# A change to a kernel

A Trainium2 kernel in raw Bass. Each change is traced through the code before it is run; then its result is given, and at the end why.

## The inputs

From the reference program:

~~~python
D_MODEL = 1024
BATCH = 1
SEQ = 512
DEPTH = 2
GRID_W = 64
CTX_LEN = 256
NORM_EPS = 1e-6
SSM_HEADS = 16
SSM_HEAD_DIM = 64
SSM_INNER = SSM_HEADS * SSM_HEAD_DIM
SSM_STATE = 128
SSM_GROUPS = 2
SSM_GN = SSM_GROUPS * SSM_STATE
SSM_XBC = SSM_INNER + 2 * SSM_GN
SSM_PROJ = SSM_INNER + SSM_XBC + 2 * SSM_HEADS
SSM_CONV_W = 5
SSD_CHUNK = 128
DT_MIN = 0.001
DT_MAX = 0.1
NA_HEADS = 16
NA_HEAD_DIM = 64
NA_INNER = NA_HEADS * NA_HEAD_DIM
NA_ROWS = 8
NA_COLS = 16
AB_PROJ = SSM_PROJ + 3 * NA_INNER
AB_OUT = SSM_INNER + NA_INNER
GQA_HEADS = 16
GQA_KV_HEADS = 4
GQA_HEAD_DIM = 64
GQA_Q = GQA_HEADS * GQA_HEAD_DIM
GQA_KV = GQA_KV_HEADS * GQA_HEAD_DIM
GQA_PROJ = GQA_Q + 2 * GQA_KV
Q_BLOCK = 128
ROPE_THETA = 10000.0
N_EXPERTS = 32
N_GROUPS = 8
EXPERTS_PER_GROUP = N_EXPERTS // N_GROUPS
TOP_K = 2
D_EXPERT = 512
MOE_BLOCK = 128
kernel_name = "hybrid_ssd_natten_gqa_moe_prefix_dit"
~~~

The reference program's inputs, by name, type and shape:

~~~text
x: float32 [1, 512, 1024]
c: float32 [1, 1024]
ctx: float32 [1, 256, 1024]
c_ctx: float32 [1024]
w_mod: float32 [2, 1024, 6144]
b_mod: float32 [2, 6144]
norm1_g: float32 [2, 1024]
norm2_g: float32 [2, 1024]
final_g: float32 [1024]
ab_w_in: float32 [1, 1024, 5664]
ab_w_out: float32 [1, 2048, 1024]
ssm_conv_w: float32 [1, 5, 1536]
ssm_conv_b: float32 [1, 1536]
ssm_A_log: float32 [1, 2, 16]
ssm_dt_bias: float32 [1, 2, 16]
ssm_D: float32 [1, 16]
ssm_norm_g: float32 [1, 1024]
na_rpb: float32 [1, 16, 15, 31]
gqa_w_in: float32 [1, 1024, 1536]
gqa_w_out: float32 [1, 1024, 1024]
gqa_q_norm: float32 [1, 64]
gqa_k_norm: float32 [1, 64]
router_w: float32 [1024, 32]
router_bias: float32 [32]
moe_w_gate: float32 [2, 32, 1024, 512]
moe_w_up: float32 [2, 32, 1024, 512]
moe_w_down: float32 [2, 32, 512, 1024]
~~~

## The kernel

This version passes the check below. Parts that the changes do not touch are left out, as marked.

~~~python
from contextlib import ExitStack, contextmanager
import concourse.bass as bass
from concourse import mybir
F32 = mybir.dt.float32
F32R = mybir.dt.float32r
BF16 = mybir.dt.bfloat16
I32 = mybir.dt.int32
ALU = mybir.AluOpType
ACT = mybir.ActivationFunctionType
AX = mybir.AxisListType
P = 128
D = 1024
KD = D // P
N_LAT, N_CTX = 512, 256
LT, CT = N_LAT // P, N_CTX // P
# ... lines 16 to 18 left out
HEADS, HD = 16, 64
XBC = 1536
O_Z, O_XBC, O_DT, O_Q, O_K, O_V = 0, 1024, 2560, 2592, 3616, 4640
GRID = 64
NEG = -1.0e30
NE, NG, EPG, DE = 32, 8, 4, 512
CAP = TOK
BLK = 128
MOD = 6 * D
# ... lines 28 to 31 left out
C_EPS = C_IOTA + NE
# ... lines 33 to 40 left out
class Chain:
    def __init__(self, eng, sem):
        self.eng, self.sem, self.n = eng, sem, 0
    def __call__(self, ins):
        ins.then_inc(self.sem, 1)
        self.n += 1
        self.eng.wait_ge(self.sem, self.n)
class Kernel:
    def __init__(self, nc, ctx, io):
        self.nc, self.ctx, self.io = nc, ctx, io
        self.n_sems, self.stage_sems, self.old_sems = 0, [], []
        self.passed = nc.alloc_semaphore("loop_wait_passed")
        self.base = (nc.sbuf_base + 31) // 32 * 32
        self.at = 0
        def region(name, n):
            self.at += n
            return ctx.enter_context(nc.sbuf_tensor(name, [P, n], F32))[:, :]
        self.h = region("stream", NT * D).rearrange("p (t d) -> p t d", t=NT)
# ... lines 59 to 64 stand in the diff
        self.negb = region("negb", TOK)
        self.identb = region("identb", P // 2)
        self.misc_at = self.at
        self.misc = region("misc", MISC)
        self.ps = ctx.enter_context(nc.psum_tensor("ps", [P, 8, 512], F32))
        c = self.const
        self.ident = c[:, C_IDENT:C_IDENT + P]
        self.ones = c[:, C_ONES:C_ONES + P]
        self.eps = c[:, C_EPS:C_EPS + 1]
        self.xT = self.xt_r.rearrange("p (k t) -> p k t", k=KD)
# ... lines 75 to 77 left out
        self.rows = dram("rows", (TOK, D), F32).ap()
        self.slots = dram("slots", (NE * CAP, 2), I32).ap()
        self.pairs = dram("pairs", (2 * TOK, D), F32).ap()
    def overlay(self, name, start, n, dtype=F32):
        return self.nc.alloc_sbuf_tensor_at(name, [P, n], dtype, offset=self.base + 4 * start)[:, :]
    def sem(self, name):
        self.n_sems += 1
        s = self.nc.alloc_semaphore(f"{name}_{self.n_sems}")
        self.stage_sems.append(s)
        return s
    @contextmanager
    def stage(self):
        if self.old_sems:
            self.nc.clear_and_free_semaphores(self.old_sems)
        self.old_sems, self.stage_sems = self.stage_sems, []
        with self.nc.Block() as block:
            yield block
    def mod_row(self, cond, layer, i):
        o = layer * MOD + i * D
        return self.mods[cond:cond + 1, o:o + D].to_broadcast([P, D])
def load_stage(k):
    nc, io = k.nc, k.io
# ... lines 100 to 103 left out
    with k.stage() as block:
# ... lines 105 to 118 left out
        def _(dve):
# ... lines 120 to 122 left out
            negb = k.negb.bitcast(BF16).rearrange("p (g t l) -> p g t l", g=2, t=NT)
# ... lines 124 to 126 left out
def modulation_stage(k):
    nc, io = k.nc, k.io
    cond_in, cond_T, cond_ready = k.sem("cond_in"), k.sem("cond_T"), k.sem("cond_ready")
    bias_in, prod_done, added, stored = k.sem("bmod_in"), k.sem("mod_prod"), k.sem("mod_added"), k.sem("mods_out")
    SLOTS, CH = 4, 512
    w_in = [k.sem(f"wmod_in{s}") for s in range(SLOTS)]
# ... lines 133 to 135 left out
    wring = k.rw[:, 0:SLOTS * KD * CH].rearrange("p (s k n) -> p s k n", s=SLOTS, k=KD)
    row = k.r23[0:2, :]
    with k.stage() as block:
        @block.sync
        def _(sp):
# ... lines 141 to 145 left out
            for j in range(n_chunks):
                layer, c0 = divmod(j * CH, MOD)
                if j >= SLOTS:
                    sp.wait_ge(prod_done, j - SLOTS + 1)
                sp.dma_start(wring[:, j % SLOTS],
                             io["w_mod"][layer, :, c0:c0 + CH].rearrange("(k p) n -> p k n", p=P))\
                    .then_inc(w_in[j % SLOTS], 16)
# ... lines 153 to 156 left out
        def _(act):
            act.wait_ge(cond_T, 1)
            act.activation(c_cols, k.ps[:, 7, 0:16], ACT.Silu).then_inc(cond_ready, 1)
        @block.tensor
        def _(pe):
            pe.wait_ge(cond_in, 32)
            pe.transpose(k.ps[:, 7, 0:16], c_rows, k.ident[0:16, 0:16]).then_inc(cond_T, 1)
            pe.wait_ge(cond_ready, 1)
            for j in range(n_chunks):
                pe.wait_ge(w_in[j % SLOTS], 16 * (j // SLOTS + 1))
                if j >= 4:
                    pe.wait_ge(added, j - 3)
                for kk in range(KD):
                    mm = pe.matmul(k.ps[0:2, j % 4, :], c_cols[:, kk:16:8], wring[:, j % SLOTS, kk, :],
                                   start=(kk == 0), stop=(kk == KD - 1))
                mm.then_inc(prod_done, 1)
        @block.vector
        def _(dve):
            dve.wait_ge(bias_in, 32)
            for j in range(n_chunks):
# ... lines 177 to 183 stand in the diff
    squared, root, rooted = k.sem("squared"), k.sem("root"), k.sem("rstd")
    rows_ready, gain_ready, chain = k.sem("rows_ready"), k.sem("gain_ready"), k.sem("norm_chain")
    turned, copied = k.sem("turned"), k.sem("turned_copied")
    stored = [k.sem(f"rows_stored{s}") for s in range(2)]
    nr = 2 if mod else 1
    gains = scratch[:, 0:nr * D].rearrange("p (c d) -> p c d", c=nr)
    shifts = scratch[:, 2 * D:4 * D].rearrange("p (c d) -> p c d", c=2)
    g = scratch[:, 4 * D:5 * D] if mod else gains[:, 0, :]
    xn = scratch[:, 5 * D:7 * D].rearrange("p (s d) -> p s d", s=2)
    junk = scratch[:, 7 * D:8 * D]
    stat = k.misc[:, 0:3 * NT].rearrange("p (a t) -> p a t", a=3)
    dst = rows_out if rows_out is not None else out
    with k.stage() as block:
        @block.sync
        def _(sp):
            sp.dma_start(g, g_row.to_broadcast([P, D])).then_inc(g_in, 16)
            if mod:
# ... lines 201 to 206 stand in the diff
                    sp.dma_start(dst[t * P:(t + 1) * P, :], xn[:, i % 2, :]).then_inc(stored[i % 2], 16)
                for s in range(2):
                    sp.wait_ge(stored[s], 16 * (T // 2))
        @block.scalar
        def _(act):
            link = Chain(act, squared)
            for i, t in enumerate(tiles):
                link(act.activation(junk, src(t), ACT.Square, accum_out=stat[:, 0, i:i + 1]))
            act.activation(stat[:, 1, 0:T], stat[:, 0, 0:T], ACT.Sqrt, bias=k.eps, scale=1.0 / D).then_inc(root, 1)
            if xT is not None:
                for i, t in enumerate(tiles):
                    act.wait_ge(turned, i + 1)
                    act.activation(xT[:, :, t * P:(t + 1) * P],
                                   k.ps[:, 2 * (i % 2):2 * (i % 2) + 2, :].rearrange("p a (b c) -> p (a b) c", c=P),
                                   ACT.Copy).then_inc(copied, 1)
        @block.vector
        def _(dve):
            link = Chain(dve, chain)
            dve.wait_ge(g_in, 16)
            if mod:
# ... lines 227 to 233 left out
            if mod:
                dve.wait_ge(gain_ready, 2)
            for i, t in enumerate(tiles):
                cond = (0 if t < LT else 1) if mod else 0
                if i >= 2:
                    if xT is not None:
                        dve.wait_ge(turned, i - 1)
                    if dst is not None:
                        dve.wait_ge(stored[i % 2], 16 * (i // 2))
                last = dve.scalar_tensor_tensor(out=xn[:, i % 2, :], in0=src(t), scalar=stat[:, 2, i:i + 1],
                                                in1=gains[:, cond, :], op0=ALU.mult, op1=ALU.mult)
                if mod:
                    link(last)
                    last = dve.tensor_tensor(xn[:, i % 2, :], xn[:, i % 2, :], shifts[:, cond, :], ALU.add)
                last.then_inc(rows_ready, 1)
        if xT is not None:
            @block.tensor
            def _(pe):
                for i in range(T):
# ... lines 253 to 258 left out
                    tr.then_inc(turned, 1)
def product_stage(k, name, chunks, ring, jobs, evacuate, extra=None):
    nc = k.nc
    R = len(ring)
    w_in = [k.sem(f"{name}_w_in{s}") for s in range(R)]
    prod = k.sem(f"{name}_prod")
# ... lines 265 to 269 left out
    def slot(c):
        kk, n = chunks[c].shape[1], chunks[c].shape[2]
        return ring[c % R][:, 0:kk * n].rearrange("p (k n) -> p k n", k=kk)
    with k.stage() as block:
        @block.sync
        def _(sp):
            n_extra = extra(sp, extra_in) if extra else 0
            for c, src in enumerate(chunks):
                if c >= R:
                    sp.wait_ge(prod, max(last_use[:c - R + 1]) + 1)
                sp.dma_start(slot(c), src).then_inc(w_in[c % R], 16)
        @block.tensor
        def _(pe):
            for j, (used, shape, operands, _) in enumerate(jobs):
                for c in used:
                    pe.wait_ge(w_in[c % R], 16 * (c // R + 1))
# ... lines 286 to 289 left out
                for i, (lhsT, rhs) in enumerate(pairs):
                    mm = pe.matmul(k.ps[0:shape[0], j % 8, 0:shape[1]], lhsT, rhs,
                                   start=(i == 0), stop=(i == len(pairs) - 1))
                mm.then_inc(prod, 1)
        def take(which, eng):
            link = Chain(eng, chain)
            for j, job in enumerate(jobs):
                if job[3] == which:
                    eng.wait_ge(prod, j + 1)
# ... lines 299 to 304 left out
        def _(dve):
            if extra:
                dve.wait_ge(extra_in, extra.count)
            take("v", dve)
def copy_out(which, eng, dst, src, scale=None):
    if which == "s":
        return eng.activation(dst, src, ACT.Copy, scale=1.0 if scale is None else scale)
# ... lines 312 to 323 left out
def token_major_jobs(k, chunk, n, tiles, jobs, dsts, dst_of, engine=None):
# ... lines 325 to 329 left out
def ssd_views(k):
# ... lines 331 to 334 left out
    at = 0
# ... lines 336 to 376 left out
def conv_stage(k, v):
    nc, io = k.nc, k.io
# ... lines 379 to 381 left out
    turned, copied = k.sem("xs_turned"), k.sem("xs_copied")
# ... lines 383 to 386 left out
    raw, conv = v["raw"], v["conv"]
# ... lines 388 to 392 left out
    with k.stage() as block:
# ... lines 394 to 411 left out
        def _(dve):
# ... lines 413 to 439 left out
            for c in range(12):
# ... lines 441 to 444 left out
                for w in range(1, 5):
                    last = dve.scalar_tensor_tensor(out=conv[:, c % 2, :], in0=raw[:, c, w:w + CONV_W],
# ... lines 447 to 467 left out
            for i in range(NT):
                dve.wait_ge(turned, i + 1)
                src = k.ps[:, 2 * (i % 2):2 * (i % 2) + 2, :].rearrange("p a n -> p (a n)")
# ... lines 471 to 487 left out
        def _(pe):
# ... lines 489 to 493 left out
            for d in range(2):
                for half, (t0, t1) in enumerate(((0, LT), (LT, NT))):
                    for t in range(t0, t1):
                        mm = pe.matmul(k.ps[0:16, 4 + 2 * d + half, (t - t0) * P:(t - t0 + 1) * P],
# ... lines 498 to 521 left out
def ssd_diagonal_stage(k, v):
# ... lines 523 to 525 left out
    yprod, y_ok, chain = k.sem("ydiag_prod"), k.sem("ydiag_taken"), k.sem("ydiag_chain")
    raw = v["raw"]
    rows = (v["rowf"], v["rowb"])
    negb = k.negb.bitcast(BF16).rearrange("p (g n) -> p g n", g=2)
# ... lines 530 to 534 left out
    with k.stage() as block:
        @block.tensor
        def _(pe):
            for g in range(2):
                for t in range(NT):
                    c = slice(latent_col(t), latent_col(t) + P)
                    mm = pe.matmul(k.ps[:, 2 * g + t // LT, (t % LT) * P:(t % LT + 1) * P], raw[:, 8 + g, c],
# ... lines 542 to 544 left out
            def broadcast(u):
# ... lines 546 to 548 left out
                for bank, (a, b) in enumerate(((0, 512), (512, TOK))):
                    out = k.ps[:, 2 * (u % 2) + bank, 0:b - a]
                    pe.matmul(out, v["sel"][0:16, h * P:(h + 1) * P], rows[d][:, a:b], start=True, stop=False)
                    mm = pe.matmul(out, k.identb.bitcast(BF16), negb[:, d, a:b], start=False, stop=True)
# ... lines 553 to 555 left out
            for h in range(HEADS):
# ... lines 557 to 563 left out
                for t in range(NT):
                    for d in range(2):
                        mm = pe.matmul(k.ps[:, 4 + h % 2, t * HD:(t + 1) * HD],
# ... lines 567 to 604 left out
def ssd_states_stage(k, v):
    nc = k.nc
    weighted, off_prod, st_prod = k.sem("x_weighted"), k.sem("yoff_prod"), k.sem("state_prod")
    state_ok, y_ok, chain = k.sem("state_ready"), k.sem("yoff_taken"), k.sem("state_chain")
    raw, S, xw, yo = v["raw"], v["state"], v["xw"], v["yo"]
# ... lines 610 to 619 left out
    with k.stage() as block:
        @block.tensor
        def _(pe):
            for n, (i, d) in enumerate(steps):
                t = order[d][i]
                c = slice(latent_col(t), latent_col(t) + P)
                if i > 0:
                    pe.wait_ge(state_ok, n - 1)
                    for g in range(2):
                        mm = pe.matmul(k.ps[:, 4 * d + g, :], raw[:, 10 + g, c], S[:, d, g * 512:(g + 1) * 512],
                                       start=True, stop=True)
                    mm.then_inc(off_prod, 1)
                if i < NT - 1:
                    pe.wait_ge(weighted, n + 1)
                    for g in range(2):
                        mm = pe.matmul(k.ps[:, 4 * d + 2 + g, :], v["btok"][:, t, g * P:(g + 1) * P],
# ... lines 636 to 701 left out
    (ps, pn), (step, n) = ap.ap
    return bass.AP(ap.tensor, ap.offset + (P - 1) * step, [[ps, pn], [P * step, n // P], [-step, P]])
def attention_stage(k, name, qT, kT, vv, oT, n_ctx_units, bias, pt, pt_ctx):
# ... lines 705 to 708 left out
    turned, pt_ok = k.sem(f"{name}_probs_T"), k.sem(f"{name}_probs_T_copied")
# ... lines 710 to 727 left out
    with k.stage() as block:
        if bias is not None:
            @block.sync
            def _(sp):
                for h in range(HEADS):
                    if h >= 2:
                        sp.wait_ge(mx_done, (h - 2) * U + LT)
                    for r in range(2):
                        base = k.rpb_flat[0:1, 64 + h * 15 * 31 + 31 * (1 - r) + 15 - (GRID - 1):]
                        src = bass.AP(base.tensor, base.offset, [[1, GRID], [31, 14], [1, GRID]])
# ... lines 738 to 740 left out
        def _(pe):
# ... lines 742 to 758 left out
            def values(i):
# ... lines 760 to 764 left out
                for kt in range(keys):
                    src = pt_ctx[:, h % 2, kt, :] if is_ctx else pt[:, h % 2, kt, :]
                    mm = pe.matmul(k.ps[:, 6 + i % 2, 0:src.shape[1]], vv(h, kt + (LT if is_ctx else 0)), src,
# ... lines 768 to 779 left out
        def _(act):
            for n in range(N + 2):
# ... lines 782 to 792 left out
                if n >= 2:
# ... lines 794 to 799 left out
                    if is_lat(m):
                        dst = pt[:, h % 2, :, u * P:(u + 1) * P]
                        src = k.ps[:, 4:6, :].rearrange("p a (b n) -> p (a b) n", n=P)[:, 0:NT, :]
                    else:
                        dst = pt_ctx[:, h % 2, :, (u - LT) * P:(u - LT + 1) * P]
                        src = k.ps[:, 4, 0:CT * P].rearrange("p (b n) -> p b n", n=P)
                    act.activation(dst, src, ACT.Copy).then_inc(pt_ok, 1)
        @block.vector
        def _(dve):
            link = Chain(dve, chain)
            def maximum(n):
# ... lines 811 to 819 left out
                if n >= 3:
                    dve.wait_ge(turned, n - 2)
# ... lines 822 to 837 left out
            def take(i):
# ... lines 839 to 842 left out
                src = k.ps[r:r + HD, 6 + i % 2, 0:b - a]
                if bias is not None and not is_ctx:
                    src = backwards(src)
                dve.tensor_copy(oT[r:r + HD, h // 2, a:b].rearrange("p (u t) -> p u t", t=P),
                                src if len(src.shape) == 3 else src.rearrange("p (u t) -> p u t", t=P)).then_inc(o_ok, 1)
# ... lines 848 to 856 left out
def output_stage(k, name, w, lhs_tiles, tiles, layer, ring, scratch):
# ... lines 858 to 870 left out
    def load_gates(sp, sem):
        for cond in range(conds):
            sp.dma_start(gate[:, cond, :], k.mod_row(cond, layer, 2)).then_inc(sem, 16)
    load_gates.count = 16 * conds
# ... lines 875 to 880 left out
def router_stage(k, T, r):
    nc, io = k.nc, k.io
# ... lines 883 to 886 left out
    at = 0
# ... lines 888 to 899 left out
    rw = part(KD, NE)
# ... lines 901 to 907 left out
    M = part(T, NE)
# ... lines 909 to 917 left out
    with k.stage() as block:
        @block.sync
        def _(sp):
            sp.dma_start(rw, io["router_w"].rearrange("(k p) e -> p k e", p=P)).then_inc(rw_in, 16)
            sp.dma_start(rb, io["router_bias"].rearrange("(a e) -> a e", a=1).to_broadcast([P, NE])).then_inc(rb_in, 16)
# ... lines 923 to 939 left out
        def _(pe):
            pe.wait_ge(rw_in, 16)
            for t in range(T):
                for kk in range(KD):
                    mm = pe.matmul(k.ps[:, 7, t * NE:(t + 1) * NE], k.xT[:, kk, t * P:(t + 1) * P], rw[:, kk, :],
                                   start=(kk == 0), stop=(kk == KD - 1))
            mm.then_inc(logit, 1)
# ... lines 947 to 951 left out
            for u in range(T):
                mm = pe.matmul(k.ps[:, 5, 0:NE], k.ones, M[:, u, :], start=(u == 0), stop=(u == T - 1))
            mm.then_inc(ranked, 1)
        @block.scalar
        def _(act):
            act.wait_ge(logit, 1)
            act.activation(s, k.ps[:, 7, 0:T * NE].rearrange("p (t e) -> p t e", t=T), ACT.Sigmoid).then_inc(sig, 1)
        @block.vector
        def _(dve):
# ... lines 961 to 983 left out
            for dst, src in ((b_in, sb), (s_in, s)):
                link(tt(prod.rearrange("p t (g j) -> p t g j", j=EPG), src.rearrange("p t (g j) -> p t g j", j=EPG),
# ... lines 986 to 991 left out
            for c, (oh, vm) in enumerate(((oh1, vm1), (oh2, vm2))):
# ... lines 993 to 996 left out
                link(tt(OH[c], b2(e_of[c], NE), iota.unsqueeze(1).to_broadcast([P, T, NE]), ALU.is_equal))
# ... lines 998 to 1005 left out
            for c in range(2):
                link(tt(prod, OH[c], k.ps[:, 6, 0:T * NE].rearrange("p (t e) -> p t e", t=T), ALU.mult))
                link(dve.tensor_reduce(rank[c], prod, AX.X, ALU.add))
                link(ts(e_of[c], e_of[c], float(CAP), None, ALU.mult))
                dve.tensor_tensor(dest[:, :, c], e_of[c], rank[c], ALU.add).then_inc(dest_ok, 1)
            link(dve.tensor_reduce(cmax, k.ps[:, 5, 0:NE], AX.X, ALU.max))
            link(ts(r["more"], cmax, float(BLK) + 0.5, None, ALU.is_gt))
# ... lines 1013 to 1041 stand in the diff
        mm = pe.matmul(out, stat[a], move[b], start=(first and i == 0), stop=(last and i == 2))
    return mm
def expert_loop(eng):
    for e in (0, 1):
        yield 0, e, e
    with eng.Fori(1, NE // 2 - 1) as i:
        yield i, 0, 2 * i
        yield i, 1, 2 * i + 1
    for e in (NE - 2, NE - 1):
        yield NE // 2 - 1, e % 2, e
def wait_from(eng, sem, n):
# ... lines 1053 to 1059 stand in the diff
    return pool.indirect_dma_start(out=dst, out_offset=None, in_=k.rows,
                                   in_offset=bass.IndirectOffsetOnAxis(ap=idx[:, 0:1], axis=0),
                                   bounds_check=TOK - 1, oob_is_err=False)
def scatter_rows(k, pool, T, src, idx):
# ... lines 1064 to 1193 stand in the diff
    gu_done, d_done, x_turned, xT_ok = k.sem("more_gu"), k.sem("more_down"), k.sem("more_rows_T"), k.sem("more_rows_T_copied")
# ... lines 1195 to 1202 stand in the diff
                yield e * J + j + 1
    with k.stage() as block:
        @block.sync
        def _(sp):
            more = sp.value_load(r["more"][0:1, 0:1], min_val=0, max_val=1)
            with sp.If(more > 0):
                with sp.Fori(0, NE) as e:
                    for dst, src in ((wg, io["moe_w_gate"]), (wu, io["moe_w_up"]), (wd, io["moe_w_down"])):
                        sp.dma_start(dst, src[layer, bass.ds(e, 1)].rearrange("a (k p) n -> p (a k) n", p=P))\
                            .then_inc(w_in, 16)
                    with sp.Fori(0, J) as j:
                        n = e * J + j + 1
                        sp.dma_start(idx, k.slots[bass.ds(e * CAP + j * BLK + BLK, P), :]).then_inc(idx_in, 16)
                        wait_alone(k, sp, y_out, 16 * n)
        @block.gpsimd
        def _(pool):
            more = pool.value_load(r["more"][0:1, 0:1], min_val=0, max_val=1)
            with pool.If(more > 0):
                for n in blocks(pool):
                    wait_alone(k, pool, idx_in, 16 * n)
                    gather_rows(k, pool, xb, idx).then_inc(x_in, 16)
                    wait_alone(k, pool, y_ok, n)
                    scatter_rows(k, pool, T, yo, idx).then_inc(y_out, 16)
                    wait_alone(k, pool, y_out, 16 * n)
        @block.tensor
        def _(pe):
            more = pe.value_load(r["more"][0:1, 0:1], min_val=0, max_val=1)
            with pe.If(more > 0):
                with pe.Fori(0, NE) as e:
                    wait_alone(k, pe, w_in, 48 * e + 48)
                    with pe.Fori(0, J) as j:
                        n = e * J + j + 1
                        pe.wait_ge(x_in, 16 * n)
                        for kk in range(KD):
                            tr = pe.transpose(k.ps[:, 4 + kk // 4, (kk % 4) * P:(kk % 4 + 1) * P],
                                              xb[:, kk * P:(kk + 1) * P], k.ident)
                        tr.then_inc(x_turned, 1)
                        pe.wait_ge(xT_ok, n)
                        for bank, w in ((0, wg), (1, wu)):
                            for kk in range(KD):
                                mm = pe.matmul(k.ps[:, bank, :], xT[:, kk, :], w[:, kk, :],
                                               start=(kk == 0), stop=(kk == KD - 1))
                        mm.then_inc(gu_done, 1)
                        pe.wait_ge(hid_ok, n)
                        for kk in range(DE // P):
                            tr = pe.transpose(k.ps[:, 6, kk * P:(kk + 1) * P], hid[:, kk * P:(kk + 1) * P], k.ident)
                        tr.then_inc(h_turned, 1)
                        pe.wait_ge(hT_ok, n)
                        for half in range(2):
                            for kk in range(DE // P):
                                mm = pe.matmul(k.ps[:, 2 + half, :], hT[:, kk, :],
                                               wd[:, kk, half * 512:(half + 1) * 512],
                                               start=(kk == 0), stop=(kk == DE // P - 1))
                        mm.then_inc(d_done, 1)
                        wait_alone(k, pe, y_ok, n)
        @block.scalar
        def _(act):
            more = act.value_load(r["more"][0:1, 0:1], min_val=0, max_val=1)
            with act.If(more > 0):
                for n in blocks(act):
                    act.wait_ge(x_turned, n)
                    act.activation(xT, k.ps[:, 4:6, :].rearrange("p a (b t) -> p (a b) t", t=P), ACT.Copy)\
                        .then_inc(xT_ok, 1)
                    act.wait_ge(gu_done, n)
                    act.activation(sg, k.ps[:, 0, :], ACT.Silu).then_inc(silu_ok, 1)
                    act.wait_ge(h_turned, n)
                    act.activation(hT, k.ps[:, 6, :].rearrange("p (b t) -> p b t", t=P), ACT.Copy).then_inc(hT_ok, 1)
        @block.vector
        def _(dve):
            more = dve.value_load(r["more"][0:1, 0:1], min_val=0, max_val=1)
            with dve.If(more > 0):
                for n in blocks(dve):
                    dve.wait_ge(silu_ok, n)
                    dve.tensor_tensor(hid, sg, k.ps[:, 1, :], ALU.mult).then_inc(hid_ok, 1)
                    dve.wait_ge(d_done, n)
                    dve.tensor_copy(yo, k.ps[:, 2:4, :].rearrange("p a n -> p (a n)")).then_inc(y_ok, 1)
def combine_stage(k, layer, T, r):
# ... lines 1280 to 1284 left out
    with k.stage() as block:
        @block.sync
        def _(sp):
            for cond in range(conds):
                sp.dma_start(r["gate"][:, cond, :], k.mod_row(cond, layer, 5)).then_inc(gate_in, 16)
# ... lines 1290 to 1296 left out
        def _(dve):
            link = Chain(dve, chain)
            dve.wait_ge(gate_in, 16 * conds)
            for t in range(T):
                a, b = buf[:, t % 2, 0, :], buf[:, t % 2, 1, :]
                dve.wait_ge(y_in[t % 2], 32 * (t // 2 + 1))
                link(dve.tensor_scalar(a, a, r["wts"][:, 0, t:t + 1], None, ALU.mult))
                link(dve.scalar_tensor_tensor(out=a, in0=b, scalar=r["wts"][:, 1, t:t + 1], in1=a,
                                              op0=ALU.mult, op1=ALU.add))
                link(dve.tensor_tensor(a, a, r["gate"][:, 0 if t < LT else 1, :], ALU.mult))
# ... lines 1307 to 1314 stand in the diff
    combine_stage(k, layer, T, r)
def gqa_project_stage(k, g):
    w = k.io["gqa_w_in"][0]
    chunks = [weight_chunk(w, i * 512, 512) for i in range(3)]
    jobs, dsts = [], []
# ... lines 1320 to 1322 left out
    product_stage(k, "gqkv", chunks, g["ring"], jobs,
                  lambda which, eng, j, ps, link: copy_out(which, eng, dsts[j], ps))
def gqa_rope_stage(k, g):
    nc, io = k.nc, k.io
# ... lines 1327 to 1329 left out
    q_ok, k_ok, v_ok, turned, copied = k.sem("q_roped"), k.sem("k_roped"), k.sem("v_doubled"), k.sem("qk_T"), k.sem("qk_T_copied")
# ... lines 1331 to 1335 left out
    at = 128 + 8 * LT * H2
    sq_q = g["small"][:, at:at + LT * HEADS].rearrange("p (t h) -> p t h", t=LT)
    sq_k = g["small"][:, at + 64:at + 64 + NT * KV].rearrange("p (t h) -> p t h", t=NT)
# ... lines 1339 to 1343 left out
    with k.stage() as block:
# ... lines 1345 to 1349 left out
        def _(act):
# ... lines 1351 to 1355 left out
            for i in range(LT + NT):
                act.wait_ge(turned, i + 1)
                if i < NT:
                    act.activation(g["kT"][:, :, i * P:(i + 1) * P],
                                   k.ps[:, 2 * (i % 2), :].rearrange("p (b t) -> p b t", t=P), ACT.Copy)\
                        .then_inc(copied, 1)
                else:
                    t = i - NT
                    act.activation(g["qT"][:, :, t * P:(t + 1) * P],
                                   k.ps[:, 2 * (i % 2):2 * (i % 2) + 2, :].rearrange("p a (b t) -> p (a b) t", t=P),
                                   ACT.Copy).then_inc(copied, 1)
# ... lines 1367 to 1374 left out
        def _(dve):
# ... lines 1376 to 1392 left out
            def rope(x, out, heads, a, t):
                parts = [tmp[:, b * 512:b * 512 + heads * H2].rearrange("p (h n) -> p h n", h=heads) for b in range(4)]
# ... lines 1395 to 1411 left out
        def _(pe):
            for i in range(LT + NT):
# ... lines 1414 to 1425 left out
                tr.then_inc(turned, 1)
# ... lines 1427 to 1454 left out
def layer_odd(k):
# ... lines 1456 to 1469 left out
    def half(h):
# ... lines 1471 to 1524 left out
    arrays, io = {}, {}
# ... lines 1526 to 1529 left out
        io[name] = nc.dram_tensor(f"in_{name}_dram", a.shape, _mybir.dt.from_np(a.dtype), kind="ExternalInput").ap()
# ... lines 1531 to 1535 left out
~~~

## The check

Each version is built for the chip and then run in the instruction-level simulator with its race detector on. The run must end, and the outputs must be finite and agree with the reference within bounds. A version can fail by a data race, a semaphore race, a deadlock, NaN or inf, wrong values, a read of memory that it has not written, or a refusal by the build. The simulator fills memory that was never written with NaN and refuses most reads of bytes that still belong to an earlier tile. The race detector takes semaphore waits and drains, with what follows from them, as order. Queue order serves between TensorE's matmuls and transposes, except in the row-tile case below; on another engine it does not order a compute instruction's write after an earlier compute instruction's read, whatever the distance. It also counts as data races, when nothing orders them, two engines on one PSUM bank and 32-partition quadrant, reads included; two matmuls from different row tiles of one tiling mode into one bank and quadrant; and two Pool instructions in which different Q7 cores both read or both write the same 16 partitions, the cores being counted from each operand's start partition. A wait on an engine's compute instruction covers its earlier compute instructions. Most reads of SBUF or PSUM bytes last written under another tensor's name are refused, padding included.

## Change 1, to the kernel above

~~~diff
--- before.py
+++ after.py
@@ -59,6 +59,7 @@
         self.big_at = self.at
         self.xt_r = region("xt", NT * D)
         self.rw = region("work", 21600)
+        self.results_at = self.at
         self.r23 = region("results", 2 * NT * D)
         self.r2, self.r3 = self.r23[:, 0:NT * D], self.r23[:, NT * D:]
         self.const = region("const", C_END)
@@ -177,7 +178,7 @@
                 dve.wait_ge(prod_done, j + 1)
                 part = row[:, j * CH:(j + 1) * CH]
                 dve.tensor_tensor(part, k.ps[0:2, j % 4, :], part, ALU.add).then_inc(added, 1)
-def norm_stage(k, src, tiles, g_row, mod, xT, scratch, rows_out=None, out=None):
+def norm_stage(k, src, tiles, g_row, mod, xT, scratch, rows_out=None, out=None, prefetch=None):
     nc = k.nc
     T = len(tiles)
     g_in, mod_in = k.sem("gain_in"), k.sem("mod_in")
@@ -201,6 +202,8 @@
                 for cond in range(2):
                     sp.dma_start(gains[:, cond, :], k.mod_row(cond, mod[0], mod[1])).then_inc(mod_in, 16)
                     sp.dma_start(shifts[:, cond, :], k.mod_row(cond, mod[0], mod[2])).then_inc(mod_in, 16)
+            if prefetch:
+                prefetch(sp)
             if dst is not None:
                 for i, t in enumerate(tiles):
                     sp.wait_ge(rows_ready, i + 1)
@@ -1013,29 +1016,37 @@
 def moe_views(k):
     r = {}
     W = KD * DE
-    raw = k.overlay("expert_raw", k.big_at, 3 * W)
-    parts = k.overlay("expert_parts", k.big_at + 3 * W, 6 * W, F32R)
-    rows = k.overlay("expert_rows", k.big_at + 9 * W, 2 * D + 2 * DE)
+    raw = k.overlay("expert_raw", k.results_at, 3 * W)
+    parts = k.overlay("expert_parts", k.big_at, 6 * W, F32R)
+    rows = k.overlay("expert_rows", k.big_at + 6 * W, 2 * D)
     def tiles(ap, at, kk, n):
         return ap[:, at:at + kk * n].rearrange("p (k n) -> p k n", k=kk)
     for i, (nm, kk) in enumerate((("wg", KD), ("wu", KD), ("wd", DE // P))):
         r[nm] = tiles(raw, i * W, kk, W // kk)
         r[nm + "_hi"], r[nm + "_lo"] = [tiles(parts, (2 * i + j) * W, kk, W // kk) for j in range(2)]
-    r["xb"] = [rows[:, s * D:(s + 1) * D] for s in range(2)]
-    r["sg"], r["hid"] = [rows[:, 2 * D + s * DE:2 * D + (s + 1) * DE] for s in range(2)]
+    r["xb"], r["yo"] = rows[:, 0:D], rows[:, D:2 * D]
+    r["hid"] = k.negb[:, 0:DE]
     m = k.misc
     r["idx"] = [m[:, 2 * s:2 * s + 2].bitcast(I32) for s in range(2)]
     r["more"] = m[:, 4:5].bitcast(I32)
     r["wts"] = m[:, 8:8 + 2 * NT].rearrange("p (c t) -> p c t", c=2)
     r["idxs"] = m[:, 32:32 + 2 * NE].bitcast(I32).rearrange("p (e w) -> p e w", w=2)
-    r["yo"] = m[:, 32 + 2 * NE:32 + 2 * NE + D]
-    turned = k.overlay("expert_rows_T", k.misc_at + 32 + 2 * NE + D, 2 * D + 2 * DE, F32R)
-    r["xT_hi"], r["xT_lo"] = [tiles(turned, s * D, KD, P) for s in range(2)]
-    r["hT_hi"], r["hT_lo"] = [tiles(turned, 2 * D + s * DE, DE // P, P) for s in range(2)]
-    plain = k.overlay("more_rows_T", k.big_at + 3 * W, D + DE)
-    r["xT"], r["hT"] = tiles(plain, 0, KD, P), tiles(plain, D, DE // P, P)
+    turned = k.overlay("expert_rows_T", k.misc_at + 32 + 2 * NE, 4 * D, F32R)
+    r["xT"] = [[tiles(turned, (2 * s + j) * D, KD, P) for j in range(2)] for s in range(2)]
+    hidden = k.overlay("expert_hidden_T", k.big_at + 6 * W + 2 * D, 2 * DE, F32R)
+    r["hT"] = [tiles(hidden, j * DE, DE // P, P) for j in range(2)]
+    plain = k.overlay("more_rows_T", k.big_at, D + 2 * DE)
+    r["more_xT"], r["more_hT"], r["more_sg"] = tiles(plain, 0, KD, P), tiles(plain, D, DE // P, P), plain[:, D + DE:]
+    r["w_in"] = {n: [k.nc.alloc_semaphore(f"{n}{p}_in_{k.n_sems}") for p in range(2)] for n in KINDS}
     r["gate"] = k.xt_r[:, 4 * D:6 * D].rearrange("p (c d) -> p c d", c=2)
     return r
+KINDS = ("wg", "wu", "wd")
+def load_piece(k, layer, r, eng, n, p, e):
+    src = k.io[{"wg": "moe_w_gate", "wu": "moe_w_up", "wd": "moe_w_down"}[n]]
+    w = (src[layer, bass.ds(e, 1)] if not isinstance(e, int) else src[layer, e:e + 1])
+    half = r[n].shape[1] // 2
+    eng.dma_start(r[n][:, p * half:(p + 1) * half, :],
+                  w.rearrange("a (k p) n -> p (a k) n", p=P)[:, p * half:(p + 1) * half, :]).then_inc(r["w_in"][n][p], 16)
 THREE = ((0, 0), (0, 1), (1, 0))
 def split_products(pe, out, stat, move, first=True, last=True):
     for i, (a, b) in enumerate(THREE):
@@ -1053,7 +1064,7 @@
     if not isinstance(n, int) or n > 0:
         eng.wait_ge(sem, n)
 def wait_alone(k, eng, sem, n):
-    eng.wait_ge(sem, n)
+    wait_from(eng, sem, n)
     if not isinstance(n, int):
         eng.sem_inc(k.passed, 1)
 def gather_rows(k, pool, dst, idx):
@@ -1064,130 +1075,171 @@
     return pool.indirect_dma_start(out=k.pairs, out_offset=bass.IndirectOffsetOnAxis(ap=idx[:, 1:2], axis=0),
                                    in_=src, in_offset=None, bounds_check=2 * T * P - 1, oob_is_err=False)
 def experts_stage(k, layer, T, r):
-    nc, io = k.nc, k.io
-    kinds = ("wg", "wu", "wd")
-    src_of = {"wg": io["moe_w_gate"], "wu": io["moe_w_up"], "wd": io["moe_w_down"]}
-    w_in = {n: k.sem(f"{n}_in") for n in kinds}
-    hi_ok = {n: k.sem(f"{n}_high") for n in kinds}
-    lo_ok = {n: k.sem(f"{n}_low") for n in kinds}
-    used = {n: k.sem(f"{n}_prod") for n in kinds}
-    x_in = [k.sem(f"rows_in{s}") for s in range(2)]
-    y_out = k.sem("pair_rows_out")
+    nc = k.nc
+    hi_ok = {n: k.sem(f"{n}_high") for n in KINDS}
+    lo_ok = {n: k.sem(f"{n}_low") for n in KINDS}
+    used = {n: k.sem(f"{n}_prod") for n in KINDS}
+    x_in, y_out = k.sem("rows_in"), k.sem("pair_rows_out")
     x_turned, xhi_ok, xT_ok, silu_ok, hid_ok = (k.sem("rows_T"), k.sem("rows_T_high"), k.sem("rows_T_low"),
                                                 k.sem("gate_silu"), k.sem("hidden"))
     h_turned, hhi_ok, hT_ok, y_ok, idx_ok = (k.sem("hidden_T"), k.sem("hidden_T_high"), k.sem("hidden_T_low"),
                                              k.sem("y_copied"), k.sem("idx_staged"))
-    def is_last(e):
-        return isinstance(e, int) and e == NE - 1
+    def is_last(e, ahead=0):
+        return isinstance(e, int) and e + ahead >= NE - 1
+    def piece(ap, p):
+        half = ap.shape[1] // 2
+        return ap[:, p * half:(p + 1) * half]
     x_ps = k.ps[:, 4:6, :].rearrange("p a (b t) -> p (a b) t", t=P)
     h_ps = k.ps[:, 6, :].rearrange("p (b t) -> p b t", t=P)
     with k.stage() as block:
+        k.stage_sems += [s for n in KINDS for s in r["w_in"][n]]
         @block.sync
         def _(sp):
+            def load(n, p, e):
+                sp.wait_ge(lo_ok[n], 2 * e - 1 + p)
+                load_piece(k, layer, r, sp, n, p, e)
+            for p in range(2):
+                load("wg", p, 1)
             for i, s, e in expert_loop(sp):
-                for n in kinds:
-                    wait_from(sp, lo_ok[n], e)
-                    w = src_of[n][layer, bass.ds(e, 1)] if not isinstance(e, int) else src_of[n][layer, e:e + 1]
-                    sp.dma_start(r[n], w.rearrange("a (k p) n -> p (a k) n", p=P)).then_inc(w_in[n], 16)
+                if not is_last(e):
+                    for p in range(2):
+                        load("wu", p, e + 1)
+                    if not is_last(e, 1):
+                        for p in range(2):
+                            load("wg", p, e + 2)
+                    for p in range(2):
+                        load("wd", p, e + 1)
         @block.gpsimd
         def _(pool):
-            def fetch(i, s, e):
-                wait_from(pool, y_out, 16 * (e - 1))
+            def stage_index(slot, count, e):
                 at = r["idxs"][:, e, :] if isinstance(e, int) else r["idxs"][:, bass.ds(e, 1), :].rearrange("p a w -> p (a w)")
-                pool.tensor_copy(r["idx"][s], at).then_inc(idx_ok, 1)
-                wait_from(pool, x_turned, e - 1)
-                wait_alone(k, pool, idx_ok, e + 1)
-                gather_rows(k, pool, r["xb"][s], r["idx"][s]).then_inc(x_in[s], 16)
-            fetch(0, 0, 0)
-            fetch(0, 1, 1)
+                pool.tensor_copy(r["idx"][slot], at).then_inc(idx_ok, 1)
+                wait_alone(k, pool, idx_ok, count)
+            def fetch(e):
+                wait_alone(k, pool, x_in, 16 * e)
+                stage_index(0, e + 1 if isinstance(e, int) and e < 2 else 2 * e - 1, e)
+                wait_alone(k, pool, x_turned, e)
+                gather_rows(k, pool, r["xb"], r["idx"][0]).then_inc(x_in, 16)
+            fetch(0)
+            fetch(1)
             for i, s, e in expert_loop(pool):
+                if not is_last(e, 1):
+                    fetch(e + 2)
+                wait_alone(k, pool, y_out, 16 * e)
+                stage_index(1, NE + e + 1 if is_last(e, 1) else 2 * e + 4, e)
                 wait_alone(k, pool, y_ok, e + 1)
-                scatter_rows(k, pool, T, r["yo"], r["idx"][s]).then_inc(y_out, 16)
-                if not isinstance(e, int) or e + 2 < NE:
-                    fetch(i + 1, s, e + 2)
+                scatter_rows(k, pool, T, r["yo"], r["idx"][1]).then_inc(y_out, 16)
             pool.wait_ge(y_out, 16 * NE)
         @block.tensor
         def _(pe):
-            def turn_rows(count, s):
-                pe.wait_ge(x_in[s], count)
+            def turn_rows(e):
+                pe.wait_ge(x_in, 16 * e + 16)
+                wait_from(pe, xT_ok, e)
                 for kk in range(KD):
                     tr = pe.transpose(k.ps[:, 4 + kk // 4, (kk % 4) * P:(kk % 4 + 1) * P],
-                                      r["xb"][s][:, kk * P:(kk + 1) * P], k.ident)
+                                      r["xb"][:, kk * P:(kk + 1) * P], k.ident)
                 tr.then_inc(x_turned, 1)
-            turn_rows(16, 0)
+            def gate_up(n, p, s, e):
+                pe.wait_ge(lo_ok[n], 2 * e + 1 + p)
+                for kk in range(p * KD // 2, (p + 1) * KD // 2):
+                    mm = split_products(pe, k.ps[:, 0 if n == "wg" else 1, :], [x[:, kk, :] for x in r["xT"][s]],
+                                        (r[n + "_hi"][:, kk, :], r[n + "_lo"][:, kk, :]), kk == 0, kk == KD - 1)
+                mm.then_inc(used[n], 1)
+            turn_rows(0)
+            pe.wait_ge(xT_ok, 1)
+            for p in range(2):
+                gate_up("wg", p, 0, 0)
+            turn_rows(1)
             for i, s, e in expert_loop(pe):
-                pe.wait_ge(xT_ok, e + 1)
-                for bank, n in enumerate(("wg", "wu")):
-                    pe.wait_ge(lo_ok[n], e + 1)
-                    for kk in range(KD):
-                        mm = split_products(pe, k.ps[:, bank, :], (r["xT_hi"][:, kk, :], r["xT_lo"][:, kk, :]),
-                                            (r[n + "_hi"][:, kk, :], r[n + "_lo"][:, kk, :]), kk == 0, kk == KD - 1)
-                    mm.then_inc(used[n], 1)
+                wait_from(pe, hid_ok, e)
+                for p in range(2):
+                    gate_up("wu", p, s, e)
                 if not is_last(e):
-                    turn_rows(16 * (i + 1 + s), 1 - s)
+                    pe.wait_ge(silu_ok, e + 1)
+                    pe.wait_ge(xT_ok, e + 2)
+                    gate_up("wg", 0, 1 - s, e + 1)
                 pe.wait_ge(hid_ok, e + 1)
                 for kk in range(DE // P):
                     tr = pe.transpose(k.ps[:, 6, kk * P:(kk + 1) * P], r["hid"][:, kk * P:(kk + 1) * P], k.ident)
                 tr.then_inc(h_turned, 1)
-                pe.wait_ge(lo_ok["wd"], e + 1)
+                if not is_last(e):
+                    gate_up("wg", 1, 1 - s, e + 1)
+                if not is_last(e, 1):
+                    turn_rows(e + 2)
                 wait_from(pe, y_ok, e)
                 pe.wait_ge(hT_ok, e + 1)
-                for half in range(2):
-                    c = slice(half * 512, (half + 1) * 512)
-                    for kk in range(DE // P):
-                        mm = split_products(pe, k.ps[:, 2 + half, :], (r["hT_hi"][:, kk, :], r["hT_lo"][:, kk, :]),
-                                            (r["wd_hi"][:, kk, c], r["wd_lo"][:, kk, c]), kk == 0, kk == DE // P - 1)
-                mm.then_inc(used["wd"], 1)
+                for p in range(2):
+                    pe.wait_ge(lo_ok["wd"], 2 * e + 1 + p)
+                    for half in range(2):
+                        c = slice(half * 512, (half + 1) * 512)
+                        for kk in range(p * DE // P // 2, (p + 1) * DE // P // 2):
+                            mm = split_products(pe, k.ps[:, 2 + half, :], [x[:, kk, :] for x in r["hT"]],
+                                                (r["wd_hi"][:, kk, c], r["wd_lo"][:, kk, c]),
+                                                kk == 0, kk == DE // P - 1)
+                    mm.then_inc(used["wd"], 1)
         @block.scalar
         def _(act):
-            def high(n, e):
-                act.wait_ge(w_in[n], 16 * (e + 1))
-                wait_from(act, used[n], e)
-                act.activation(r[n + "_hi"], r[n], ACT.Copy).then_inc(hi_ok[n], 1)
-            def copy_rows_T(count):
-                act.wait_ge(x_turned, count)
-                act.activation(r["xT_hi"], x_ps, ACT.Copy).then_inc(xhi_ok, 1)
-            copy_rows_T(1)
-            for n in kinds:
-                high(n, 0)
+            def high(n, p, e):
+                act.wait_ge(r["w_in"][n][p], 16 * (e + 1))
+                wait_from(act, used[n], 2 * e - 1 + p)
+                act.activation(piece(r[n + "_hi"], p), piece(r[n], p), ACT.Copy).then_inc(hi_ok[n], 1)
+            def high_rows_T(s, e):
+                act.wait_ge(x_turned, e + 1)
+                act.activation(r["xT"][s][0], x_ps, ACT.Copy).then_inc(xhi_ok, 1)
+            def copy_y(e):
+                act.wait_ge(used["wd"], 2 * e + 2)
+                wait_from(act, y_out, 16 * e)
+                act.activation(r["yo"], k.ps[:, 2:4, :].rearrange("p a n -> p (a n)"), ACT.Copy).then_inc(y_ok, 1)
+            high("wg", 0, 0)
+            high_rows_T(0, 0)
+            high("wg", 1, 0)
+            high_rows_T(1, 1)
             for i, s, e in expert_loop(act):
-                act.wait_ge(used["wg"], e + 1)
-                act.activation(r["sg"], k.ps[:, 0, :], ACT.Silu).then_inc(silu_ok, 1)
+                act.wait_ge(used["wg"], 2 * e + 2)
+                act.activation(r["hid"], k.ps[:, 0, :], ACT.Silu).then_inc(silu_ok, 1)
+                for p in range(2):
+                    high("wu", p, e)
+                if not isinstance(e, int) or e > 0:
+                    copy_y(e - 1)
                 if not is_last(e):
-                    high("wg", e + 1)
-                    copy_rows_T(e + 2)
+                    for p in range(2):
+                        high("wg", p, e + 1)
                 act.wait_ge(h_turned, e + 1)
-                act.activation(r["hT_hi"], h_ps, ACT.Copy).then_inc(hhi_ok, 1)
-                if not is_last(e):
-                    high("wu", e + 1)
-                    high("wd", e + 1)
+                act.activation(r["hT"][0], h_ps, ACT.Copy).then_inc(hhi_ok, 1)
+                if not is_last(e, 1):
+                    high_rows_T(s, e + 2)
+                for p in range(2):
+                    high("wd", p, e)
+            copy_y(NE - 1)
         @block.vector
         def _(dve):
-            def low(n, e):
-                dve.wait_ge(hi_ok[n], e + 1)
-                dve.tensor_tensor(r[n + "_lo"], r[n], r[n + "_hi"].bitcast(F32), ALU.subtract).then_inc(lo_ok[n], 1)
-            def low_rows_T(count):
-                dve.wait_ge(xhi_ok, count)
-                dve.tensor_tensor(r["xT_lo"], x_ps, r["xT_hi"].bitcast(F32), ALU.subtract).then_inc(xT_ok, 1)
-            low_rows_T(1)
-            for n in kinds:
-                low(n, 0)
+            def low(n, p, e):
+                dve.wait_ge(hi_ok[n], 2 * e + 1 + p)
+                dve.tensor_tensor(piece(r[n + "_lo"], p), piece(r[n], p), piece(r[n + "_hi"], p).bitcast(F32),
+                                  ALU.subtract).then_inc(lo_ok[n], 1)
+            def low_rows_T(s, e):
+                dve.wait_ge(xhi_ok, e + 1)
+                dve.tensor_tensor(r["xT"][s][1], x_ps, r["xT"][s][0].bitcast(F32), ALU.subtract).then_inc(xT_ok, 1)
+            low("wg", 0, 0)
+            low_rows_T(0, 0)
+            low("wg", 1, 0)
+            low_rows_T(1, 1)
             for i, s, e in expert_loop(dve):
+                for p in range(2):
+                    low("wu", p, e)
+                if not is_last(e):
+                    low("wg", 0, e + 1)
                 dve.wait_ge(silu_ok, e + 1)
-                dve.wait_ge(used["wu"], e + 1)
-                dve.tensor_tensor(r["hid"], r["sg"], k.ps[:, 1, :], ALU.mult).then_inc(hid_ok, 1)
+                dve.wait_ge(used["wu"], 2 * e + 2)
+                dve.tensor_tensor(r["hid"], r["hid"], k.ps[:, 1, :], ALU.mult).then_inc(hid_ok, 1)
                 if not is_last(e):
-                    low_rows_T(e + 2)
+                    low("wg", 1, e + 1)
                 dve.wait_ge(hhi_ok, e + 1)
-                dve.tensor_tensor(r["hT_lo"], h_ps, r["hT_hi"].bitcast(F32), ALU.subtract).then_inc(hT_ok, 1)
-                if not is_last(e):
-                    low("wg", e + 1)
-                    low("wu", e + 1)
-                dve.wait_ge(used["wd"], e + 1)
-                wait_from(dve, y_out, 16 * e)
-                dve.tensor_copy(r["yo"], k.ps[:, 2:4, :].rearrange("p a n -> p (a n)")).then_inc(y_ok, 1)
-                if not is_last(e):
-                    low("wd", e + 1)
+                dve.tensor_tensor(r["hT"][1], h_ps, r["hT"][0].bitcast(F32), ALU.subtract).then_inc(hT_ok, 1)
+                if not is_last(e, 1):
+                    low_rows_T(s, e + 2)
+                for p in range(2):
+                    low("wd", p, e)
 def more_blocks_stage(k, layer, T, r):
     nc, io = k.nc, k.io
     w_in, idx_in, x_in, y_out = k.sem("more_w_in"), k.sem("more_idx_in"), k.sem("more_rows_in"), k.sem("more_pairs_out")
@@ -1195,8 +1247,8 @@
     silu_ok, hid_ok, h_turned, hT_ok, y_ok = (k.sem("more_silu"), k.sem("more_hidden"), k.sem("more_hidden_T"),
                                               k.sem("more_hidden_T_copied"), k.sem("more_y"))
     J = T * P // BLK - 1
-    wg, wu, wd, xT, sg, hid, hT, yo = [r[n] for n in ("wg", "wu", "wd", "xT", "sg", "hid", "hT", "yo")]
-    xb, idx = r["xb"][0], r["idx"][0]
+    wg, wu, wd, yo, hid, xb, idx = [r[n] for n in ("wg", "wu", "wd", "yo", "hid", "xb")] + [r["idx"][0]]
+    xT, hT, sg = r["more_xT"], r["more_hT"], r["more_sg"]
     def blocks(eng):
         with eng.Fori(0, NE) as e:
             with eng.Fori(0, J) as j:
@@ -1307,8 +1359,12 @@
                 dve.tensor_tensor(k.h[:, t, :], k.h[:, t, :], a, ALU.add).then_inc(done, 1)
 def moe(k, layer, T, xT_scratch):
     r = moe_views(k)
+    def first_expert(sp):
+        for n in KINDS:
+            for p in range(2):
+                load_piece(k, layer, r, sp, n, p, 0)
     norm_stage(k, lambda t: k.h[:, t, :], range(T), k.io["norm2_g"][layer:layer + 1, :], (layer, 4, 3), k.xT,
-               k.rw[:, 0:8 * D], rows_out=k.rows)
+               k.rw[:, 0:8 * D], rows_out=k.rows, prefetch=first_expert)
     router_stage(k, T, r)
     experts_stage(k, layer, T, r)
     more_blocks_stage(k, layer, T, r)
~~~

### Trace

1. Hunks in order.
   - `results_at` marks the offset of `results`.
   - `norm_stage` gains `prefetch`, called on SP after the modulation loads.
   - `moe_views` moves `expert_raw` to `results_at`, `expert_parts` to `big_at`, and `xb`/`yo` to one `expert_rows` tile. `hid` moves into `negb`, the `xT` parts are doubled, `hT` gets its own overlay, and six `w_in` semaphores are allocated.
   - `load_piece` loads half a weight.
   - `wait_alone` now skips an int 0.
   - `experts_stage` is rewritten on all five engines, by halves on SP, PE, ACT and DVE. `more_blocks_stage` renames its views. `moe` prefetches expert 0.

2. Space, with W = 8*512 = 4096 floats. From `big_at`: parts 24576, rows 2048, hidden 1024, ending at 27648. `xt` plus `work` is 6144 + 21600 = 27744, so `results` is not entered. Raw is 3W = 12288, and `results` is 2*6*1024 = 12288, exact. The misc tail is 32 + 64 + 4096 = 4192; formerly it was 96 + 1024 + 3072 = 4192. `hid` takes 512 of `negb`'s 768 floats.

3. Who still needs `negb`? Its printed readers are the masks of `ssd_diagonal_stage`. With DEPTH 2, layer 1 is the GQA layer, so a clobber in layer 0's MoE comes after the last printed reader. The Silu writes `hid` under the same name before any read.

4. Does the prefetch hit live bytes? During the norm, `results` must be idle: the source is `k.h`, scratch is `k.rw[:, 0:8 * D]`, the target is `xT` in `xt`, and statistics are in misc. The router's scratch base is in left-out lines, so nothing can be claimed for it. Its printed operands are `k.xT`, PSUM and small views.

5. Lifetime of `w_in`. They are not in `stage_sems` during norm and router, so the clears at those stage entries do not list them. `k.stage_sems += ...` runs inside the experts stage, after the swap. The more-blocks entry clears only the experts' own set, and the combine entry clears `w_in`. Names end in `n_sems`, which differs between the two layers. Each semaphore has one DMA in flight: `load` for e waits `lo_ok[n] >= 2e-1+p`, which follows `high`'s wait for 16e.

6. Loads. `low(n,p,e)` brings `lo_ok` to 2e+1+p. Before the loop, wg for e=1 waits 1, 2. Trip 0 loads wu1 (waits 1, 2), wg2 (3, 4), wd1 (1, 2). Trip 29 loads wu30, wg31, wd30. Trip 30 loads wu31, wd31. Trip 31 loads nothing. Shapes: wg half is 4 blocks of 512, wd half is 2 blocks of 1024.

7. Pool counts. fetch(0) gives `idx_ok` 1, fetch(1) gives 2. Trip 0: fetch(2) waits 2*2-1 = 3, the scatter index waits 4. Trip 1: 5, 6. Trip 29: fetch(31) 61, then 62. Trips 30 and 31: 32+31 = 63, then 64. These match the copies. Overwriting `idx[0]` follows `x_in >= 16e`, and `idx[1]` follows `y_out >= 16e`. The single `xb` is refilled after `x_turned >= e`. No two gathers share `x_in` in flight.

8. Does `xb` get all its rows? The gather skips out-of-bounds rows, and who fills padding indices is in left-out lines. The gather call is unchanged, and the old `xb` was likewise a new overlay with no printed memset; the printed lines show no new exposure.

9. PE prologue. `turn_rows(0)` gives `x_turned` 1. ACT and DVE order high/low wg half 0, rows 0, wg half 1, rows 1. PE runs wg(0) on `lo_ok` 1, 2, then `turn_rows(1)` on `xT_ok >= 1`. ACT's `high_rows_T(1,1)` writes the other `xT` slot. No circular wait appears.

10. Middle trip e. PE does wu(e). It then waits `silu_ok` e+1 before bank 0 and `xT_ok` e+2, given by DVE in trip e-1. wg half 0 of e+1 needs `lo_ok` 2e+3, and DVE produces it before its `silu_ok` wait. ACT's `high("wg")` needs `used` 2e+1+p, met by wg(e). ACT's `copy_y(e-1)` stands before that and needs `used["wd"]` 2e, from PE's trip e-1, plus scatter e-2. Could Pool block it? Pool's trip e-2 needs `x_turned` e, from `turn_rows(e-1)` earlier still. PE's `turn_rows(e+2)` needs gather e+2, which follows scatter e-1, which follows `copy_y(e-1)`; that needs nothing later on PE. No cycle.

11. Last trips. ACT's e=30 still does high wg 31 and copies y 29. At e=31 it skips wg, does hT and wd, and `copy_y(31)` follows on `used["wd"]` 64. Pool ends on 16*32. PE's last turn is e=29 for 31, matching ACT's and DVE's last rows calls.

12. Buffer reuse. `xT[s]` is overwritten for e+2 after `x_turned` e+3; PE issued wg(e) and wu(e) before those transposes, and a wait covers earlier PE instructions. `hT` for e follows `h_turned` e+1, after the down matmuls of e-1. `hid` is rewritten by Silu e+1 after `used["wg"]` 2e+4, which follows the hidden transposes. DVE's in-place multiply waits `silu_ok`. `yo` is rewritten after `y_out >= 16e`. High halves wait `used`, and low halves inherit that through `hi_ok`.

13. PSUM. Bank 0 is ordered by `silu_ok`, bank 1 by `hid_ok` e, banks 2-3 by `y_ok` e, banks 4-5 by `xT_ok` e, and bank 6 by `hT_ok` from the previous trip. ACT and DVE share 4-5 and 6 through `xhi_ok`/`hhi_ok`. wg is split around transposes in bank 6. The Trainium skill's PSUM page confines a first matmul's clear to its own bank, so bank 0's partial survives; the same holds for banks 2 and 3 across the wd halves.

14. More-blocks: seven names unpack from six plus `idx`; `more_sg` is 512 wide. Each view is written before it is read. ACT may write fp32 from PSUM to SBUF, and each DVE op takes at most one PSUM tensor.

15. Weighing: no printed line gives a fault. The riskiest new access is the prefetch into `results`, still in flight across the router. It is closed for the norm by `k.rw[:, 0:8 * D]`, but for the router it depends on unseen scratch. Next riskiest is the single `hid`, closed by `act.wait_ge(used["wg"], 2 * e + 2)`. The forecast is a pass.

Verdict before the run: it passes the check (chance of passing: 77 in 100).

### Result

The version passed the check.

## Why change 1 passed

A near version deadlocked:

~~~text
DeadlockException: Deadlock detected!
simulate(): machine quiescent with 15 timeline(s) still parked — deadlock:
  Core 0: PL waits for ACT, ACT waits for PE, PE waits for PL.
  The program has branches, so an instruction said to be still to come may never run.
  Core 0: PL is stuck at I-7101 (RegisterMove, just before kernel.py:1075): y_copied_165 (Sem138) is 0 and must be >= 1.
~~~

From that version to this one:

~~~diff
--- before.py
+++ after.py
@@ -1065,5 +1065,5 @@
         eng.wait_ge(sem, n)
 def wait_alone(k, eng, sem, n):
-    eng.wait_ge(sem, n)
+    wait_from(eng, sem, n)
     if not isinstance(n, int):
         eng.sem_inc(k.passed, 1)
@@ -1112,18 +1112,22 @@
         @block.gpsimd
         def _(pool):
-            def fetch(s, e):
-                wait_from(pool, y_out, 16 * (e - 1))
+            def stage_index(slot, count, e):
                 at = r["idxs"][:, e, :] if isinstance(e, int) else r["idxs"][:, bass.ds(e, 1), :].rearrange("p a w -> p (a w)")
-                pool.tensor_copy(r["idx"][s], at).then_inc(idx_ok, 1)
-                wait_from(pool, x_turned, e)
-                wait_alone(k, pool, idx_ok, e + 1)
-                gather_rows(k, pool, r["xb"], r["idx"][s]).then_inc(x_in, 16)
-            fetch(0, 0)
-            fetch(1, 1)
+                pool.tensor_copy(r["idx"][slot], at).then_inc(idx_ok, 1)
+                wait_alone(k, pool, idx_ok, count)
+            def fetch(e):
+                wait_alone(k, pool, x_in, 16 * e)
+                stage_index(0, e + 1 if isinstance(e, int) and e < 2 else 2 * e - 1, e)
+                wait_alone(k, pool, x_turned, e)
+                gather_rows(k, pool, r["xb"], r["idx"][0]).then_inc(x_in, 16)
+            fetch(0)
+            fetch(1)
             for i, s, e in expert_loop(pool):
+                if not is_last(e, 1):
+                    fetch(e + 2)
+                wait_alone(k, pool, y_out, 16 * e)
+                stage_index(1, NE + e + 1 if is_last(e, 1) else 2 * e + 4, e)
                 wait_alone(k, pool, y_ok, e + 1)
-                scatter_rows(k, pool, T, r["yo"], r["idx"][s]).then_inc(y_out, 16)
-                if not is_last(e, 1):
-                    fetch(s, e + 2)
+                scatter_rows(k, pool, T, r["yo"], r["idx"][1]).then_inc(y_out, 16)
             pool.wait_ge(y_out, 16 * NE)
         @block.tensor
~~~

The easiest place to break was Pool's order inside one trip. On PE, `turn_rows(e + 2)` waits `x_in` for gather e+2 and stands before the `wd` products of expert e. ACT's `copy_y(e)`, which raises `y_ok` to e+1, needs `used["wd"]` at 2e+2, so it needs those products.

The near version put `wait_alone(k, pool, y_ok, e + 1)` and the scatter ahead of `fetch(s, e + 2)`. In trip 0 PE then needs `x_in` at 48, but gather 2 sits behind `y_ok >= 1`. That increment waits for `used["wd"]` at 2, which PE gives only after `turn_rows(2)`. The message shows this ring, PL for ACT, ACT for PE, PE for PL, with `y_copied_165` at 0 and needing 1.

Here `fetch(e + 2)` comes before the `y_ok` wait, so the latest scatter that gather e+2 needs is e-1; its own wait on `x_turned` at e+2 is met by `turn_rows(e + 1)`, which for e >= 1 PE issues in trip e-1 and for e = 0 in its prologue. `copy_y(e - 1)` depends on down products that PE issued in trip e-1.

The early fetch would overwrite the index that scatter e still needs, so scatter has its own: `stage_index(1, ...)` and `r["idx"][1]`. The deciding rule comes from the code: each engine blocks at its own wait.

The trace in hindsight. The forecast was right. Step 10 decided it: "needs gather e+2, which follows scatter e-1" is the edge that the near version had as scatter e. Step 7's counts recount correctly: 1, 2, then 3 and 4, 61 and 62, 63, 64. Step 2's space also holds, 27648 against 27744. Step 4 left the router's scratch open and step 8 left the padding indices open, both on left-out lines; step 3 knew only the printed readers of `negb`. The pass settles these for the checked run in the simulator; a chip run is not run.

To carry over. When a consumer engine prefetches input e+2 before finishing expert e, check that the engine issuing that fetch does so before it waits for expert e's output, and that the earlier fetch does not overwrite an index the pending scatter still reads.
